# Ordering of the first RWKV sigmoid stage on ScalarE against the key normalisation on VectorE over the shared `tmp` scratch

A Trainium2 kernel in raw Bass, reviewed for correctness before it was run.

## The reference

~~~python
import math
import jax
import jax.numpy as jnp
from jax import lax
import numpy as np
D_MODEL = 1024
BATCH = 1
SEQ = 512
DEPTH = 2
DEC_BATCH = 1
DEC_SEQ = 256
PAST_LEN = 128
GRID_W = 64
HEAD_DIM = 64
D_MIX = D_MODEL
A_HEADS = 4
A_DIM = A_HEADS * HEAD_DIM
A_LORA_W = 32
A_LORA_A = 32
A_LORA_G = 64
B_HEADS = 8
B_DIM = B_HEADS * HEAD_DIM
NA_KH_MAX = 8
NA_KW = 16
C_DIM = D_MIX - A_DIM - B_DIM
C_GROUPS = C_DIM // HEAD_DIM
HY_ORDER = 2
HY_BANDS = 16
HY_EMB = 1 + 2 * HY_BANDS
HY_FF = 64
HY_FAST_DECAY_PCT = 0.3
HY_SLOW_DECAY_PCT = 1.5
HY_TARGET = 1e-2
D_FF = 2816
NORM_EPS = 1e-5
GN_EPS = 64e-5
A_COLS = 3 * A_DIM + 2 * A_LORA_W + 2 * A_LORA_A + A_LORA_G
B_COLS = 3 * B_DIM
C_COLS = (HY_ORDER + 1) * C_DIM
N_PROJ = A_COLS + B_COLS + C_COLS
kernel_name = 'hybrid_bidir_rwkv7_natten2d_hyena_encoder'
def rms_norm(x, g):
    xf = x.astype(jnp.float32)
    y = xf * lax.rsqrt(jnp.mean(xf * xf, axis=-1, keepdims=True) + NORM_EPS)
    return (y * g.astype(jnp.float32)).astype(x.dtype)
def group_rms_norm(x, g, n_groups):
    xf = x.astype(jnp.float32)
    xg = xf.reshape(xf.shape[:-1] + (n_groups, xf.shape[-1] // n_groups))
    y = xg * lax.rsqrt(jnp.mean(xg * xg, axis=-1, keepdims=True) + NORM_EPS)
    return y.reshape(xf.shape) * g.astype(jnp.float32)
def swiglu(x, w_in, w_out):
    gate, up = jnp.split(x @ w_in, 2, axis=-1)
    return (jax.nn.silu(gate) * up) @ w_out
def shift_prev(x):
    return jnp.pad(x, ((0, 0), (1, 0), (0, 0)))[:, :-1]
def shift_next(x):
    return jnp.pad(x, ((0, 0), (0, 1), (0, 0)))[:, 1:]
def wkv7_scan(r, decay, k, v, kk, a, reverse):
    bsz, _, n_h, n = r.shape
    def step(s, inp):
        r_t, w_t, k_t, v_t, kk_t, a_t = inp
        s = (s * w_t[:, :, None, :]
             - jnp.einsum('bhij,bhj->bhi', s, kk_t)[..., None] * (kk_t * a_t)[:, :, None, :]
             + v_t[..., None] * k_t[:, :, None, :])
        return s, jnp.einsum('bhij,bhj->bhi', s, r_t)
    xs = tuple(jnp.swapaxes(t, 0, 1) for t in (r, decay, k, v, kk, a))
    s0 = jnp.zeros((bsz, n_h, n, n), jnp.float32)
    _, o = lax.scan(step, s0, xs, reverse=reverse)
    return jnp.swapaxes(o, 0, 1)
def rwkv7_direction(r, decay, k, v, kk, a, r_k, ln_g, ln_b, reverse):
    o = wkv7_scan(r, decay, k, v, kk, a, reverse)
    mu = jnp.mean(o, axis=-1, keepdims=True)
    var = jnp.mean(jnp.square(o - mu), axis=-1, keepdims=True)
    o = (o - mu) * lax.rsqrt(var + GN_EPS) * ln_g + ln_b
    return o + jnp.sum(r * k * r_k, axis=-1, keepdims=True) * v
def rwkv7_mixer(p, lp):
    bsz, t_len, _ = p.shape
    p = p.astype(jnp.float32)
    p = p + lp['rwkv_mu'] * (0.5 * (shift_prev(p) + shift_next(p)) - p)
    cuts = [A_DIM, 2 * A_DIM, 3 * A_DIM, 3 * A_DIM + 2 * A_LORA_W,
            3 * A_DIM + 2 * A_LORA_W + 2 * A_LORA_A]
    r, k, v, wd, ad, gd = jnp.split(p, cuts, axis=-1)
    wd = wd.reshape(bsz, t_len, 2, A_LORA_W)
    ad = ad.reshape(bsz, t_len, 2, A_LORA_A)
    w_log = -jax.nn.softplus(-(lp['rwkv_w0'] + jnp.einsum('btdr,drc->btdc', jnp.tanh(wd), lp['rwkv_w_up']))) - 0.5
    decay = jnp.exp(-jnp.exp(w_log))
    a = jax.nn.sigmoid(lp['rwkv_a0'] + jnp.einsum('btdr,drc->btdc', ad, lp['rwkv_a_up']))
    g = jax.nn.sigmoid(gd) @ lp['rwkv_g_up']
    def heads(t):
        return t.reshape(t.shape[:-1] + (A_HEADS, HEAD_DIM))
    kk = heads(k * lp['rwkv_k_k'])
    kk = kk / jnp.maximum(jnp.sqrt(jnp.sum(kk * kk, axis=-1, keepdims=True)), 1e-12)
    k_dir = heads(k[:, :, None, :] * (1.0 + (a - 1.0) * lp['rwkv_k_a']))
    decay, a = heads(decay), heads(a)
    r, v = heads(r), heads(v)
    ln_g = lp['rwkv_ln_g'].reshape(A_HEADS, HEAD_DIM)
    ln_b = lp['rwkv_ln_b'].reshape(A_HEADS, HEAD_DIM)
    y_fwd = rwkv7_direction(r, decay[:, :, 0], k_dir[:, :, 0], v, kk, a[:, :, 0],
                            lp['rwkv_r_k'], ln_g, ln_b, False)
    y_bwd = rwkv7_direction(r, decay[:, :, 1], k_dir[:, :, 1], v, kk, a[:, :, 1],
                            lp['rwkv_r_k'], ln_g, ln_b, True)
    return (y_fwd + y_bwd).reshape(bsz, t_len, A_DIM) * g
def neighbourhood_attention(p, rpb):
    bsz, t_len, _ = p.shape
    rows = t_len // GRID_W
    kh = min(NA_KH_MAX, rows)
    q, k, v = jnp.split(p, 3, axis=-1)
    def grid(t):
        return t.reshape(bsz, rows, GRID_W, B_HEADS, HEAD_DIM)
    q = grid(q) * (HEAD_DIM ** -0.5)
    k, v = grid(k), grid(v)
    col = jnp.arange(GRID_W)
    col_start = jnp.clip(col - NA_KW // 2, 0, GRID_W - NA_KW)
    col_ok = (col[None, :] >= col_start[:, None]) & (col[None, :] < col_start[:, None] + NA_KW)
    dx_idx = jnp.clip(col[None, :] - col[:, None] + NA_KW - 1, 0, 2 * NA_KW - 2)
    def row_block(r):
        rs = jnp.clip(r - kh // 2, 0, rows - kh)
        kb = lax.dynamic_slice_in_dim(k, rs, kh, axis=1)
        vb = lax.dynamic_slice_in_dim(v, rs, kh, axis=1)
        qr = lax.dynamic_index_in_dim(q, r, axis=1, keepdims=False)
        dy_idx = rs + jnp.arange(kh) - r + NA_KH_MAX - 1
        bias = rpb[:, dy_idx[None, :, None], dx_idx[:, None, :]].astype(jnp.float32)
        s = jnp.einsum('bqhd,bkwhd->bhqkw', qr, kb).astype(jnp.float32) + bias
        s = jnp.where(col_ok[:, None, :], s, -jnp.inf)
        pr = jax.nn.softmax(s.reshape(bsz, B_HEADS, GRID_W, kh * GRID_W), axis=-1)
        pr = pr.reshape(s.shape).astype(vb.dtype)
        return jnp.einsum('bhqkw,bkwhd->bqhd', pr, vb)
    o = lax.map(row_block, jnp.arange(rows))
    return jnp.moveaxis(o, 0, 1).reshape(bsz, t_len, B_DIM)
def hyena_filters(seq_len, lp):
    f32 = jnp.float32
    t = jnp.linspace(0.0, 1.0, seq_len, dtype=f32)[:, None]
    w = 2.0 * math.pi * jnp.arange(seq_len, dtype=f32)[:, None] / seq_len
    f = jnp.linspace(1e-4, HY_BANDS - 1, HY_BANDS, dtype=f32)[None, :]
    z = jnp.concatenate([t, jnp.cos(f * w), -jnp.sin(f * w)], axis=-1)
    freq = lp['hy_sin_freq'].astype(f32)
    h = jnp.sin(freq * (z @ lp['hy_ff_w1'].astype(f32) + lp['hy_ff_b1'].astype(f32)))
    h = jnp.sin(freq * (h @ lp['hy_ff_w2'].astype(f32) + lp['hy_ff_b2'].astype(f32)))
    h = (h @ lp['hy_ff_w3'].astype(f32)).reshape(seq_len, 2, HY_ORDER, C_DIM)
    max_decay = math.log(HY_TARGET) / HY_FAST_DECAY_PCT
    min_decay = math.log(HY_TARGET) / HY_SLOW_DECAY_PCT
    deltas = jnp.linspace(min_decay, max_decay, C_DIM, dtype=f32)
    h = h * jnp.exp(-t * jnp.abs(deltas))[:, None, None, :]
    h_fwd, h_bwd = h[:, 0], h[:, 1]
    kern = jnp.concatenate([h_fwd, jnp.zeros((1, HY_ORDER, C_DIM), f32), jnp.flip(h_bwd[1:], axis=0)], axis=0)
    return kern / jnp.sum(jnp.abs(kern), axis=0, keepdims=True)
def fft_long_conv(u, kern_fft, seq_len):
    u_fft = jnp.fft.rfft(u, n=2 * seq_len, axis=1)
    return jnp.fft.irfft(u_fft * kern_fft[None], n=2 * seq_len, axis=1)[:, :seq_len]
def hyena_mixer(p, lp):
    seq_len = p.shape[1]
    cw = lp['hy_conv_w']
    p = shift_prev(p) * cw[0] + p * cw[1] + shift_next(p) * cw[2] + lp['hy_conv_b']
    v, x1, x2 = jnp.split(p.astype(jnp.float32), HY_ORDER + 1, axis=-1)
    kern_fft = jnp.fft.rfft(hyena_filters(seq_len, lp), axis=0)
    d_skip = lp['hy_bias'].astype(jnp.float32)
    z = x1 * (fft_long_conv(v, kern_fft[:, 0], seq_len) + v * d_skip[0])
    return x2 * (fft_long_conv(z, kern_fft[:, 1], seq_len) + z * d_skip[1])
def encoder_layer(x, lp):
    x = x + 0.5 * swiglu(rms_norm(x, lp['norm_ffn1']), lp['ffn1_w_in'], lp['ffn1_w_out'])
    h = rms_norm(x, lp['norm_mix'])
    proj = h @ lp['w_in']
    pa, pb, pc = jnp.split(proj, [A_COLS, A_COLS + B_COLS], axis=-1)
    ya = rwkv7_mixer(pa, lp)
    yb = group_rms_norm(neighbourhood_attention(pb, lp['na_rpb']), lp['na_out_norm'], B_HEADS)
    yc = group_rms_norm(hyena_mixer(pc, lp), lp['hy_out_norm'], C_GROUPS)
    mixed = jnp.concatenate([ya, yb, yc], axis=-1).astype(x.dtype)
    x = x + mixed @ lp['w_out']
    x = x + 0.5 * swiglu(rms_norm(x, lp['norm_ffn2']), lp['ffn2_w_in'], lp['ffn2_w_out'])
    return x
def encoder_trunk(x, params, final_norm):
    for layer in range(DEPTH):
        lp = {name: arr[layer] for name, arr in params.items()}
        x = encoder_layer(x, lp)
    return rms_norm(x, final_norm)
def setup_inputs(seed: int = 0) -> dict:
    key = jax.random.key(seed)
    ks = iter(jax.random.split(key, 40))
    f32 = jnp.float32
    L = DEPTH
    def normal(shape, scale):
        return jax.random.normal(next(ks), shape, f32) * scale
    def uniform(shape, lo, hi):
        return jax.random.uniform(next(ks), shape, f32, lo, hi)
    def gain(shape):
        return 1.0 + 0.05 * jax.random.normal(next(ks), shape, f32)
    return {
        'x_prompt': normal((BATCH, SEQ, D_MODEL), 1.0),
        'x_sample': normal((DEC_BATCH, DEC_SEQ, D_MODEL), 1.0),
        'norm_ffn1': gain((L, D_MODEL)),
        'ffn1_w_in': normal((L, D_MODEL, 2 * D_FF), D_MODEL ** -0.5),
        'ffn1_w_out': normal((L, D_FF, D_MODEL), D_FF ** -0.5),
        'norm_mix': gain((L, D_MODEL)),
        'w_in': normal((L, D_MODEL, N_PROJ), D_MODEL ** -0.5),
        'rwkv_mu': uniform((L, A_COLS), 0.0, 1.0),
        'rwkv_w0': uniform((L, 2, A_DIM), -5.0, -0.5),
        'rwkv_w_up': normal((L, 2, A_LORA_W, A_DIM), 0.5 * A_LORA_W ** -0.5),
        'rwkv_a0': normal((L, 2, A_DIM), 0.5),
        'rwkv_a_up': normal((L, 2, A_LORA_A, A_DIM), 0.5 * A_LORA_A ** -0.5),
        'rwkv_g_up': normal((L, A_LORA_G, A_DIM), A_LORA_G ** -0.5),
        'rwkv_k_k': 0.85 + normal((L, A_DIM), 0.05),
        'rwkv_k_a': 1.0 + normal((L, A_DIM), 0.05),
        'rwkv_r_k': normal((L, A_HEADS, HEAD_DIM), 0.1),
        'rwkv_ln_g': gain((L, A_DIM)),
        'rwkv_ln_b': normal((L, A_DIM), 0.02),
        'na_rpb': normal((L, B_HEADS, 2 * NA_KH_MAX - 1, 2 * NA_KW - 1), 0.1),
        'na_out_norm': gain((L, B_DIM)),
        'hy_conv_w': normal((L, 3, C_COLS), 3 ** -0.5),
        'hy_conv_b': normal((L, C_COLS), 0.02),
        'hy_ff_w1': normal((L, HY_EMB, HY_FF), HY_EMB ** -0.5),
        'hy_ff_b1': normal((L, HY_FF), 0.5),
        'hy_ff_w2': normal((L, HY_FF, HY_FF), HY_FF ** -0.5),
        'hy_ff_b2': normal((L, HY_FF), 0.5),
        'hy_ff_w3': normal((L, HY_FF, 2 * HY_ORDER * C_DIM), HY_FF ** -0.5),
        'hy_sin_freq': gain((L, HY_FF)),
        'hy_bias': normal((L, HY_ORDER, C_DIM), 0.1),
        'hy_out_norm': gain((L, C_DIM)),
        'w_out': normal((L, D_MIX, D_MODEL), D_MIX ** -0.5),
        'norm_ffn2': gain((L, D_MODEL)),
        'ffn2_w_in': normal((L, D_MODEL, 2 * D_FF), D_MODEL ** -0.5),
        'ffn2_w_out': normal((L, D_FF, D_MODEL), D_FF ** -0.5),
        'final_norm': gain((D_MODEL,)),
    }
def reference(x_prompt, x_sample, norm_ffn1, ffn1_w_in, ffn1_w_out, norm_mix, w_in,
              rwkv_mu, rwkv_w0, rwkv_w_up, rwkv_a0, rwkv_a_up, rwkv_g_up, rwkv_k_k, rwkv_k_a,
              rwkv_r_k, rwkv_ln_g, rwkv_ln_b, na_rpb, na_out_norm, hy_conv_w, hy_conv_b,
              hy_ff_w1, hy_ff_b1, hy_ff_w2, hy_ff_b2, hy_ff_w3, hy_sin_freq, hy_bias, hy_out_norm,
              w_out, norm_ffn2, ffn2_w_in, ffn2_w_out, final_norm):
    params = {
        'norm_ffn1': norm_ffn1, 'ffn1_w_in': ffn1_w_in, 'ffn1_w_out': ffn1_w_out,
        'norm_mix': norm_mix, 'w_in': w_in,
        'rwkv_mu': rwkv_mu, 'rwkv_w0': rwkv_w0, 'rwkv_w_up': rwkv_w_up, 'rwkv_a0': rwkv_a0,
        'rwkv_a_up': rwkv_a_up, 'rwkv_g_up': rwkv_g_up, 'rwkv_k_k': rwkv_k_k, 'rwkv_k_a': rwkv_k_a,
        'rwkv_r_k': rwkv_r_k, 'rwkv_ln_g': rwkv_ln_g, 'rwkv_ln_b': rwkv_ln_b,
        'na_rpb': na_rpb, 'na_out_norm': na_out_norm,
        'hy_conv_w': hy_conv_w, 'hy_conv_b': hy_conv_b, 'hy_ff_w1': hy_ff_w1, 'hy_ff_b1': hy_ff_b1,
        'hy_ff_w2': hy_ff_w2, 'hy_ff_b2': hy_ff_b2, 'hy_ff_w3': hy_ff_w3, 'hy_sin_freq': hy_sin_freq,
        'hy_bias': hy_bias, 'hy_out_norm': hy_out_norm,
        'w_out': w_out, 'norm_ffn2': norm_ffn2, 'ffn2_w_in': ffn2_w_in, 'ffn2_w_out': ffn2_w_out,
    }
    y_prompt = encoder_trunk(x_prompt, params, final_norm)
    y_sample = encoder_trunk(x_sample, params, final_norm)
    return (y_prompt, y_sample)
_drawn_inputs = setup_inputs
def setup_inputs(seed=0):
    import zlib
    import numpy as np
    out = dict(_drawn_inputs(seed))
    spreads = {}
    factors = {'rwkv_w_up': 4.124,
     'rwkv_k_k': 3.459,
     'rwkv_ln_g': 2.741,
     'rwkv_ln_b': 3.666,
     'hy_out_norm': 2.742,
     'norm_ffn2': 3.052}
    for name, (base, spread) in spreads.items():
        noise = np.random.default_rng([zlib.crc32(name.encode()), seed]).standard_normal(out[name].shape)
        drawn = base * np.exp(spread * noise) if base else spread * noise
        out[name] = jnp.asarray(drawn.astype(out[name].dtype))
    for name, factor in factors.items():
        out[name] = (out[name] * factor).astype(out[name].dtype)
    return out
~~~

## The kernel before

This version failed with a data race:

~~~text
RaceCondition: Single-core race (core 0)
WRITE(tmp_90) without proper synchronization with prior op READ(tmp_90) which is DVE instruction #437, but this WRITE is only synchronized with DVE instructions through #436.
Prior Instruction I-28193 : DVE TensorTensor wait:S[rwkv_activated]>=3 out=[dt.float32@kk_73_set+768:[[1536, 128], [1, 768]]] in=[dt.float32@tmp_90_set:[[3072, 128], [1, 768]], dt.float32@tmp_90_set+1536:[[3072, 128], [1, 768]]] op=AluOpType.mult  update:S[rwkv_vector]++1
Current Instruction I-24880 : ACT Activation wait:S[rwkv_products]>=6 out=[dt.float32@tmp_90_set:[[3072, 128], [1, 512]]] in=[dt.float32@ps_set+2048:[[4096, 128], [1, 512]], dt.float32@par_52_set+32:[[91, 128], [1, 1]], 1, 0] func=ActivationFunctionType.Sigmoid 
~~~

Parts that the change does not touch are left out, as marked.

~~~python
from contextlib import ExitStack
import numpy as np
import concourse.bass as bass
from concourse import mybir
F32 = mybir.dt.float32
F32R = mybir.dt.float32r
BF16 = mybir.dt.bfloat16
ACT = mybir.ActivationFunctionType
ALU = mybir.AluOpType
AX = mybir.AxisListType
P = 128
LAYERS = 2
D = 1024
KT = D // P
SEQ, DEC = 512, 256
T = SEQ + DEC
SEGS = [(0, SEQ), (SEQ, DEC)]
HALF = T // 2
FF = 2816
FT = FF // P
HD = 64
GRID = 64
A_DIM, B_DIM, C_DIM = 256, 512, 256
A_TILES, C_TILES, QK_TILES, V_TILES = 8, 6, 8, 4
PROJ_TILES = A_TILES + C_TILES + QK_TILES + V_TILES
OUT_TILES = D // P
FF_BLOCKS = [(0, 8), (8, 8), (16, 6)]
FF_USES = 2 * FT + len(FF_BLOCKS) * OUT_TILES
RAWS, SPLITS = 3, 4
USES = FF_USES + PROJ_TILES + OUT_TILES + FF_USES
CH = 64
CHUNKS = T // CH
HB = CHUNKS // 2
NORM_EPS, GN_EPS = 1e-5, 64e-5
DECAY_SCALE = -float(np.exp(-0.5))
TWO_PI_HI = 6.28125
TWO_PI_LO = float(2 * np.pi - 6.28125)
MAGIC = float(1.5 * 2 ** 23)
PI = 3.1415925
NEG = -1e30
PAIRS, QUADS = 4, 12
KEYS = 256
KEY_BASE = [0, 64, 192, 256, 512, 512]
V_OF = [(0, 1), (4, 5), (5, 6), (2, 3)]
V_COLUMN = [0, 16, 32, 48, 8, 24, 40]
QUAD_OF = [(hp, 4) for hp in range(PAIRS)] + [(hp, g) for hp in range(PAIRS) for g in (0, 2)]
PCOLS = [("norm_ffn1", 8), ("norm_mix", 8), ("norm_ffn2", 8), ("rwkv_mu", 8), ("rwkv_w0", 4), ("rwkv_a0", 4),
# ... lines 48 to 50 left out
POFF = {}
NPAR = 0
# ... lines 53 to 55 left out
SCOLS = [("lora", 256), ("g_up", 256)]
SOFF = {}
NSMALL = 0
# ... lines 59 to 61 left out
CCOLS = [("ident", 128), ("ones", 128), ("blk", 128), ("masks", 512), ("eye", 64), ("alt", 1), ("wf", 6)]
COFF = {}
NCONST = 0
# ... lines 65 to 67 left out
LOW_D, LOW_O, UP_D, UP_O, LOW_S, UP_S, LOW_I, UP_I = range(8)
HCOLS = [("cos", 2048), ("sin", 2048), ("decay", 1536), ("z", 768), ("altrow", 512)]
HWCOLS = [("w1", 64), ("w2", 64), ("w3", 1024), ("skip", 512)]
HWOFF = {"w1": 0, "w2": 64, "w3": 128, "skip": 1152}
NHW = 1664
HOFF = {}
NHY = 0
# ... lines 75 to 87 left out
def build(nc, xT, wa, par_d, small_d, const_d, hy_d, hw_d, bias_d, outT):
    v_rows = nc.dram_tensor("v_rows", (LAYERS, T, B_DIM), F32).ap()
    cqk = nc.dram_tensor("conv_q_k", (LAYERS, C_TILES + QK_TILES, P, T), F32).ap()
    with ExitStack() as ctx:
        def sem(name):
            return ctx.enter_context(nc.semaphore(name))
        ctx.enter_context(nc.sbuf_tensor("fence", [P, 212000], mybir.dt.uint8))
# ... lines 95 to 102 left out
        LIMIT = 229368
        TILE = 4 * T
# ... lines 105 to 115 left out
        Z = fix.at
        Z_SPLIT = Z + 2 * KT * TILE
        Z_MIXED = Z_SPLIT + 2 * SPLITS * 4 * KT * P
        Z_AFTER = Z_MIXED + OUT_TILES * TILE
# ... lines 120 to 133 left out
        rw = Region(Z_MIXED + 2 * TILE, LIMIT)
        kk = rw("kk", [P, 2, T])
        ksum = rw("ksum", [P, 2, T])
        vtok = rw("vtok", [P, 2, CHUNKS, CH])
# ... lines 138 to 145 left out
        STAGES = 3
# ... lines 147 to 158 left out
        NR = rb("NR", [P, CHUNKS, 3, CH])
        Q = rb("Q", [P, CHUNKS, 2, CH])
        M2X = rb("M2X", [P, CHUNKS, 2, CH])
        sq_a = rb("sq_a", [P, CHUNKS, CH])
        DEAD = rb.at
# ... lines 164 to 166 left out
        ALPHA, RHO, EYE, BETA = range(4)
# ... lines 168 to 175 left out
        SCB, BIASES = 3, 4
# ... lines 177 to 204 left out
        LAG = 3
        ps = ctx.enter_context(nc.psum_tensor("ps", [P, 8, 512], F32))
# ... lines 207 to 229 left out
        L = range(LAYERS)
        DI = [(d, i) for d in range(2) for i in range(2)]
        BATCH = 11
        CHAIN_AT = {0: 2, 1: 3, 2: 4, 3: 5, 4: 6, 6: 7}
        TAIL_AT = {(2, 8): ("read", 0, 0), (2, 9): ("read", 0, 1), (3, 0): ("mean", 0, 0), (3, 1): ("mean", 0, 1),
# ... lines 235 to 255 left out
        ACT_STAGES = (2, 3, 4, 5, 7, 8, 10)
# ... lines 257 to 276 left out
        def k_rv():
            out = []
            for i in range(2):
                out += [("ksq", i), ("kmax", i), ("vt", i), ("kk", i)]
            out += [("cum", 0), ("keys", 0), ("feat_ab", 0), ("feat", 0)]
            for q in range(4):
# ... lines 283 to 506 left out
        def _(pe):
# ... lines 508 to 676 left out
            def between(l, q, s):
# ... lines 678 to 698 left out
                if q == 3 and s in (4, 5):
# ... lines 700 to 703 left out
                    for f, (t0, tn) in enumerate(SEGS):
                        m = mm(bank(3 + 4 * f, tn), cs("blk"), kk[:, s - 4, t0:t0 + tn])
                    m.then_inc(*rp.inc(l, "bonus", s - 4))
                if q == 3 and s in (6, 8):
# ... lines 708 to 847 left out
                    pe.wait_ge(*hv.at(l, "dft", o, 5))
                    if o == 0:
                        for tt in range(6):
                            if tt >= 2:
                                pe.wait_ge(*hv.at(l, "inv", 0, tt - 2))
                            s, kts = (0, 4) if tt < 4 else (1, 2)
                            out = ps[:, 4 + tt % 2, 0:256]
                            for kt in range(kts):
                                mm(out, table(hcos, kt, tt), yc[:, 4 * s + kt, :], kt == 0, False)
                                mm(out, table(hsin, kt, tt), ys[:, 4 * s + kt, :], False, False)
                            mm(out, altrow[0:1, 0:P], xnyq[0:1, s, :], False, True).then_inc(*hp.inc(l, "inv", 0, tt))
                        pe.wait_ge(*hv.at(l, "inv", 0, 5))
                    else:
                        for i in range(2):
                            if i:
                                pe.wait_ge(*hv.at(l, "inv", 1, 0))
                            for s, (t0, tn) in enumerate(SEGS):
                                kts = 4 if s == 0 else 2
                                out = bank(4 + s, tn)
                                for kt in range(kts):
                                    for tab, y in ((hcos, yc), (hsin, ys)):
                                        rhs = tab[:, kt, :] if s == 0 else tab[:, kt, 0:512:2]
                                        mm(out, y[:, 4 * s + kt, P * i:P * i + P], rhs, kt == 0 and tab is hcos, False)
                                m = mm(out, xnyq[0:1, s, P * i:P * i + P], altrow[0:1, 0:tn], False, True)
                            m.then_inc(*hp.inc(l, "inv", 1, i))
                for i in range(2):
                    gnorm()
            def attention(l):
                def scores(k):
                    hp_, g0 = QUAD_OF[k]
                    n = QUADS * l + k
                    if n >= 2:
                        pe.wait_ge(s_sm, n - 1)
                    for g in (g0, g0 + 1):
                        for a in range(2):
                            r = slice(64 * a, 64 * a + 64)
                            m = mm(ps[:, 2 * (n % 2) + a, KEYS * (g - g0):KEYS * (g - g0) + KEYS],
                                   qT[r, hp_, P * g:P * g + P], kT[r, hp_, KEY_BASE[g]:KEY_BASE[g] + KEYS])
                    m.then_inc(s_sc, 1)
                def turn(k):
                    n = QUADS * l + k
                    pe.wait_ge(s_pn, n + 1)
                    for a in range(2):
                        if n:
                            pe.wait_ge(s_tc[a], n)
                        for j in range(4):
                            m = pe.transpose(ps[:, 4 + a, P * j:P * j + P],
                                             sc[:, n % SCB, 2 * a + j // 2, P * (j % 2):P * (j % 2) + P], cs("ident"))
                        m.then_inc(s_tr, 1)
                def weigh(k):
                    hp_, g0 = QUAD_OF[k]
                    n = QUADS * l + k
                    for a in range(2):
                        pe.wait_ge(s_tc[a], n + 1)
                    if n >= 2:
                        pe.wait_ge(s_pvc, n - 1)
                    if g0 < 4:
                        pe.wait_ge(s_vw, 112 * (l + 1))
                    for e in range(2):
                        for kt in range(2):
                            j = 2 * e + kt
                            for a in range(2):
                                m = mm(ps[64 * a:64 * a + 64, 6 + n % 2, P * e:P * e + P], v_of(l, 2 * hp_ + a, g0 + e, kt),
                                       pT[:, n % 2, a, P * j:P * j + P], kt == 0, kt == 1)
                    m.then_inc(s_pv, 1)
                for k in range(QUADS + 3):
                    if k < QUADS:
                        scores(k)
                    if 2 <= k < QUADS + 2:
                        turn(k - 2)
                    if k >= 3:
                        weigh(k - 3)
                for i in range(4):
                    gnorm()
            def qkv(l):
                for i in range(QK_TILES):
                    w = tile_in(use_base(l, 1) + A_TILES + C_TILES + i)
                    if i >= 2:
                        pe.wait_ge(s_qkc, 8 * l + i - 1)
                    for s, (t0, tn) in enumerate(SEGS):
                        for c in range(KT):
                            m = mm3(bank(2 * (i % 2) + s, tn), w_k(w, c), h_k(c, slice(t0, t0 + tn)), c == 0, c == KT - 1)
                    m.then_inc(s_qk, 1)
                pe.wait_ge(s_qkc, 8 * (l + 1))
                assert SPLITS == V_TILES
                for i in range(V_TILES):
                    tile_in(use_base(l, 1) + A_TILES + C_TILES + QK_TILES + i)
                for tt in range(6):
                    if tt >= 2:
                        pe.wait_ge(s_vc, 6 * l + tt - 1)
                    for c in range(KT):
                        m = mm3(bank(tt % 2).rearrange("p (j m) -> p j m", m=P), h_k(c, slice(P * tt, P * tt + P)),
                                (wh[:, :, c, :], wl[:, :, c, :]), c == 0, c == KT - 1)
                    m.then_inc(s_qk, 1)
                pe.wait_ge(s_vc, 6 * (l + 1))
            def mix_out(l):
                for m_ in range(OUT_TILES):
                    w = tile_in(use_base(l, 2) + m_)
                    for f in range(2):
                        v = 2 * m_ + f
                        if v >= 4:
                            pe.wait_ge(s_xup, x_count(l, 2) + v - 3)
                        cols = slice(f * HALF, (f + 1) * HALF)
                        for k in range(OUT_TILES):
                            if v == 0:
                                pe.wait_ge(s_m, 8 * l + k + 1)
                            m = mm3(bank(v % 4, HALF), w_k(w, k), (mh[:, k, cols], ml[:, k, cols]), k == 0, k == 7)
                        m.then_inc(s_fo, 1)
            pe.wait_ge(s_const, 16)
            for l in L:
                pe.wait_ge(s_par, 32 * (l + 1))
                ffn(l, 0)
                for i in range(A_TILES):
                    proj(l, i)
                conv_proj(l)
                qkv(l)
                rwkv(l)
                pe.wait_ge(s_ql, 48 * (l + 1))
                attention(l)
                filters(l)
                pe.wait_ge(*hv.at(l, "kern", 5))
                pe.wait_ge(s_cl, 16 * (l + 1))
                hyena(l)
                mix_out(l)
                ffn(l, 1)
            norm()
        @block.scalar
        def _(sa):
            A = sa.activation
            norms = [0]
            gns = [0]
            steps = [0]
            def inverse_root(dst, parts, bias, scale):
                for cols, src in parts:
                    m = A(dst[:, cols], src, ACT.Ln, bias=bias, scale=scale)
                m.then_inc(s_astep, 1)
                steps[0] += 1
                sa.wait_ge(s_astep, steps[0])
                return A(dst, dst, ACT.Exp, scale=-0.5)
            def use_log_exp():
                sa.preload_act_table_set("natural_log_exp_and_others")
            def halves(b):
                return [(slice(f * HALF, (f + 1) * HALF), bank(b + f, HALF)) for f in range(2)]
            split = [0]
            def split_to(n):
                while split[0] <= min(n, LAYERS * USES - 1):
                    t = split[0]
                    sa.wait_ge(s_wa[t % RAWS], 16 * (t // RAWS + 1))
                    if t >= SPLITS:
                        sa.wait_ge(*tile_used(t - SPLITS))
                    k = tile_k(t)
                    sa.copy(wh[:, t % SPLITS, 0:k, :], wring[:, t % RAWS, 0:k, :]).then_inc(s_whi, 1)
                    split[0] += 1
            def square(m, ready):
                if ready:
                    sa.wait_ge(s_xup, ready)
                if m >= 2:
                    sa.wait_ge(s_acc, 7 * norms[0] + max(m - 2, 1))
                A(sqb[:, m % 2, :], x[:, m, :], ACT.Square).then_inc(s_sq, 1)
            def high_h(gain, c, ready):
                if ready:
                    sa.wait_ge(s_xup, ready)
                A(hh[:, c, :], x[:, c, :], ACT.Copy, scale=prm(gain, c)).then_inc(s_hhi, 1)
            def x_done(gain, m, ready):
                if gain:
                    high_h(gain, m, ready)
                square(m, ready)
            def norm():
                use_log_exp()
                sa.wait_ge(s_sum, 2 * norms[0] + 2)
                inverse_root(rstd[:, :], halves(6), eps[:, 0:1], 1.0 / D).then_inc(s_root, 1)
                norms[0] += 1
            def ffn(l, f, cap):
                n = use_base(l, 3 if f else 0)
                after = ("norm_mix", ("norm_ffn1" if l + 1 < LAYERS else None))[f]
                for b, (j0, nj) in enumerate(FF_BLOCKS):
                    for j in range(j0, j0 + nj):
                        split_to(min(n + 3, cap))
                        n += 2
                        for hf_ in range(2):
                            u = (2 * l + f) * 2 * FT + 2 * j + hf_
                            sa.wait_ge(s_gate, u + 1)
                            A(silu[:, u % 2, :], silu[:, u % 2, :], ACT.Silu).then_inc(s_silu, 1)
                            if b and j == j0 and hf_ == 0:
                                sa.wait_ge(s_fo, x_count(l, f) + 16 * b)
                            sa.wait_ge(s_mul, u + 1)
                            sa.copy(ah[:, j - j0, hf_ * HALF:(hf_ + 1) * HALF], gated[:, u % 2, :]).then_inc(s_ahi, 1)
                    for m in range(OUT_TILES):
                        split_to(min(n + 2, cap))
                        n += 1
                        if b == 2 and m == 0 and after == "norm_ffn1":
                            sa.wait_ge(s_par, 32 * (l + 2))
                        if b == 2 and m:
                            x_done(after, m - 1, x_count(l, f) + 32 + 2 * m)
                x_done(after, OUT_TILES - 1, x_count(l, f) + 48)
            def sigmoids(l, q):
                d, i = divmod(q, 2)
                sa.wait_ge(*rp.at(l, "lora", q, 1))
                if q:
                    sa.wait_ge(*rv.at(l, "feat", q - 1))
                w0, a0 = prm("rwkv_w0", q), prm("rwkv_a0", q)
                for f, (t0, tn) in enumerate(SEGS):
                    wb, ab = lora_banks(q, f)
                    A(tmp[:, 0, t0:t0 + tn], bank(wb, tn), ACT.Sigmoid, bias=w0)
                    m = A(tmp[:, 1, t0:t0 + tn], bank(ab, tn), ACT.Sigmoid, bias=a0)
                m.then_inc(*ra_.inc(l, "sig", q))
            def exps(l, q):
                use_log_exp()
                sa.wait_ge(*rv.at(l, "cum", q))
                A(tmp[:, 0, :], tmp[:, 0, :], ACT.Exp).then_inc(*ra_.inc(l, "expE", q))
                A(tmp[:, 3, :], tmp[:, 2, :], ACT.Exp).then_inc(*ra_.inc(l, "expL", q))
                sa.wait_ge(*ra_.at(l, "expL", q))
                A(tmp[:, 2, :], tmp[:, 2, :], ACT.Exp, scale=-1.0).then_inc(*ra_.inc(l, "expN", q))
            def batch(l, q, s, f):
                k, o, i, d = (l, "b", q), 4 * f, q % 2, q // 2
                h = slice(f * HB, (f + 1) * HB)
                def minus(dst, src):
                    return A(dst, src, ACT.Copy, scale=-1.0)
                sa.wait_ge(*rp.at(*k, s, f))
                if s == 2:
                    m = minus(NR[:, h, 2, :], units(o + 2))
                elif s == 3:
                    m = sa.copy(sq_c[:, h, :], units(o + 1))
                elif s == 4:
                    m = sa.copy(sq_b[:, h, :], units(o + 2))
                elif s == 5:
                    m = sa.copy(sq_c[:, h, :], units(o + 1))
                elif s == 7:
                    w = third_units(o)
                    sa.copy(by_bank(sq_a[:, h, :], 3), w[:, :, :, 0, :])
                    for a in range(2):
                        m = sa.copy(by_bank(Q[:, h, a, :], 3), w[:, :, :, 1 + a, :])
                elif s == 8:
                    m = sa.copy(sq_c[:, h, :], units(o))
                else:
                    m = sa.copy(half_cols(olocal[d], i, f), units(o + 3))
                m.then_inc(*ra_.inc(*k, s, f))
            def osq(l, d, i):
                sa.wait_ge(*rv.at(l, "ocen", d, i))
                A(tmp[:, 2 * i, :], olocal[d][:, i, :, :].rearrange("p c t -> p (c t)"), ACT.Square)\
                    .then_inc(*ra_.inc(l, "osq", d, i))
            def oroot(l, d, i, *banks):
                sa.wait_ge(*rp.at(l, "var", d, i))
                parts = [(slice(f * HALF, (f + 1) * HALF), bank(banks[f], HALF)) for f in range(2)]
                inverse_root(tmp[:, 2 * i + 1, :], parts, eps[:, 1:2], 1.0).then_inc(*ra_.inc(l, "oroot", d, i))
            def kroot(l, i):
                if i == 0:
                    use_log_exp()
                sa.wait_ge(*rv.at(l, "kmax", i))
                inverse_root(tmp[:, 2, :], [(slice(0, T), tmp[:, 2, :])], eps[:, 2:3], float(HD))\
                    .then_inc(*ra_.inc(l, "kroot", i))
            def conv_proj(l, cap):
                for i in range(C_TILES):
                    split_to(min(use_base(l, 1) + A_TILES + i + 2, cap))
                    if i == 0:
                        sa.wait_ge(s_mixd, 14 * l + A_TILES)
                        A(pa[0:64, 7, :], pa[0:64, 7, :], ACT.Sigmoid)
                        A(pa[0:64, 6, :], pa[0:64, 6, :], ACT.Tanh).then_inc(*ra_.inc(l, "tanh"))
                        sa.wait_ge(s_rtp, l + 1)
                        sa.copy(rtok[:, :], ps[:, 7, 0:6]).then_inc(s_rt, 1)
                    if i in (1, 3):
                        kroot(l, i // 2)
            def rwkv(l):
                for q in range(4):
                    for s in range(BATCH):
                        for f in range(2):
                            if s in ACT_STAGES:
                                batch(l, q, s, f)
                            if f == 0 and q == 3 and s in (0, 1):
                                osq(l, 0, s)
                            if f == 0 and q == 3 and s in (2, 3):
                                oroot(l, 0, s - 2, 3, 7)
                        if s == 5 and q < 3:
                            sigmoids(l, q + 1)
                        if s == 7 and q < 3:
                            exps(l, q + 1)
                        if q == 3 and s in (6, 8):
                            i = (s - 6) // 2
                            sa.wait_ge(*rp.at(l, "gate", i))
                            for f, (t0, tn) in enumerate(SEGS):
                                m = sa.copy(kk[:, i, t0:t0 + tn], bank(3 + 4 * f, tn))
                            m.then_inc(*ra_.inc(l, "gate", i))
                for i in range(2):
                    osq(l, 1, i)
                for i in range(2):
                    oroot(l, 1, i, 2 * i, 2 * i + 1)
            def gn(tile):
                n = gns[0]
                if n > 1:
                    sa.wait_ge(s_g4, n - 1)
                A(sqb[:, n % 2, :], mixed[:, tile, :], ACT.Square).then_inc(s_g1, 1)
                gns[0] += 1
            def gn_root(n):
                sa.wait_ge(s_g2, n + 1)
                inverse_root(sqb[:, n % 2, :], halves(2 * (n % 2)), eps[:, 0:1], 1.0).then_inc(s_g3, 1)
            def filters(l):
                sa.wait_ge(*hp.at(l, "f1"))
                sa.copy(skipb[:, :], bank(2)).then_inc(*ha.inc(l, "skip"))
                for n in (1, 2):
                    sa.wait_ge(*hv.at(l, f"a{n}"))
                    A(h1[0:64, :], arg[0:64, :], ACT.Sin).then_inc(*ha.inc(l, f"s{n}"))
                for p in range(6):
                    sa.wait_ge(*hv.at(l, "win", p))
                    if p:
                        sa.wait_ge(*hp.at(l, "fabs", p - 1))
                    A(af[:, :], hf[:, :], ACT.Abs)
                    A(ab[:, :], hb[:, :], ACT.Abs).then_inc(*ha.inc(l, "abs", p))
            def qkv(l, cap):
                for i in range(QK_TILES):
                    split_to(min(use_base(l, 1) + A_TILES + C_TILES + i + 2, cap))
                    if i == 0:
                        sigmoids(l, 0)
                    if i == 2:
                        exps(l, 0)
                split_to(cap)
                sa.wait_ge(s_rt, l + 1)
                sa.wait_ge(s_mixd, 14 * (l + 1))
                for tt in range(6):
                    sa.wait_ge(s_qk, 14 * l + 8 + tt + 1)
                    if tt > 1:
                        sa.wait_ge(s_vst[tt % 2], 48 * l + 16 * (tt // 2))
                    A(vst[:, tt % 2, :], bank(tt % 2), ACT.Copy, scale=rtok[:, tt:tt + 1]).then_inc(s_vc, 1)
            def attention(l):
                def exps(k):
                    n = QUADS * l + k
                    b = n % SCB
                    sa.wait_ge(s_sm, n + 1)
                    for u in range(4):
                        m = A(sc[:, b, u, :], sc[:, b, u, :], ACT.Exp, bias=nmax[:, b, u:u + 1], accum_out=ssum[:, b, u:u + 1])
                    m.then_inc(s_pr, 1)
                def turned(k):
                    n = QUADS * l + k
                    sa.wait_ge(s_tr, 2 * n + 2)
                    sa.copy(pT[:, n % 2, 1, :], bank(5)).then_inc(s_tc[1], 1)
                def weighed(k):
                    hp_, g0 = QUAD_OF[k]
                    n = QUADS * l + k
                    rows = 8 if g0 < 4 else 4
                    sa.wait_ge(s_pv, n + 1)
                    sa.copy(quad_columns(mixed[:, 2 + hp_, :], g0), columns(ps[:, 6 + n % 2, 0:256], rows)).then_inc(s_pvc, 1)
                for k in range(QUADS + 3):
                    if k < QUADS:
                        exps(k)
                    if 2 <= k < QUADS + 2:
                        turned(k - 2)
                    if k >= 3:
                        weighed(k - 3)
            def high_mixed(l, tiles):
                for k in tiles:
                    sa.copy(mh[:, k, :], mixed[:, k, :]).then_inc(s_mhi, 1)
            def mix_out(l):
                sa.wait_ge(s_g4, 6 * (l + 1))
                last = use_base(l, 2)
                for k in range(OUT_TILES):
                    if k == 1:
                        split_to(last)
                    high_mixed(l, [k])
                for m in range(OUT_TILES):
                    split_to(last + m + 2)
                    if m:
                        x_done("norm_ffn2", m - 1, x_count(l, 2) + 2 * m)
                x_done("norm_ffn2", OUT_TILES - 1, x_count(l, 2) + 16)
            sa.wait_ge(s_eps, 1)
            split_to(0)
            sa.wait_ge(s_par, 32)
            for c in range(KT):
                if c % 4 == 0:
                    sa.wait_ge(s_x[c // 4], 16)
                high_h("norm_ffn1", c, 0)
            split_to(1)
            for m in range(OUT_TILES):
                square(m, 0)
            for l in L:
                cap_b = use_base(l, 2) - 1
                norm()
                ffn(l, 0, cap_b)
                norm()
                for i in range(A_TILES):
                    split_to(min(use_base(l, 1) + i + 2, cap_b))
                conv_proj(l, cap_b)
                qkv(l, cap_b)
                rwkv(l)
                sa.wait_ge(*rv.at(l, "done", 1))
                use_log_exp()
                attention(l)
                sa.wait_ge(s_pvc, QUADS * (l + 1))
                for i in range(4):
                    gn(2 + i)
                    if i:
                        gn_root(6 * l + i - 1)
                gn_root(6 * l + 3)
                sa.wait_ge(s_g4, 6 * l + 4)
                filters(l)
                use_log_exp()
                for i in range(2):
                    sa.wait_ge(*hv.at(l, "inv", 1, i))
                    gn(6 + i)
                    gn_root(6 * l + 4 + i)
                mix_out(l)
                norm()
                ffn(l, 1, LAYERS * USES)
            norm()
        @block.vector
        def _(ve):
# ... lines 1252 to 1254 left out
            TT, TS, STT = ve.tensor_tensor, ve.tensor_scalar, ve.scalar_tensor_tensor
            M, AD, SU = ALU.mult, ALU.add, ALU.subtract
# ... lines 1257 to 1385 left out
            def batch(l, q, s, f):
# ... lines 1387 to 1390 left out
                X = M2X[:, h, 1, :]
# ... lines 1392 to 1447 left out
            def keys(l, q):
# ... lines 1449 to 1456 left out
                if q == 0:
                    ve.wait_ge(s_clear, l + 1)
                TT(feat[q % 2][:, :, BETA, :], by_chunk(kk[:, i, :]), by_chunk(tmp[:, 1, :]), M).then_inc(*rv.inc(l, "keys", q))
            def features(l, q, second):
                d, i = divmod(q, 2)
                F = feat[q % 2]
                if not second:
                    ve.wait_ge(*rv.at(l, "keys", q))
                    ve.wait_ge(*ra_.at(l, "expE", q))
                    TT(F[:, :, ALPHA, :], by_chunk(kk[:, i, :]), by_chunk(tmp[:, 0, :]), M)
                    ve.wait_ge(*ra_.at(l, "expN", q))
                    TT(F[:, :, BETA, :], F[:, :, BETA, :], by_chunk(tmp[:, 2, :]), M).then_inc(*rv.inc(l, "feat_ab", q))
# ... lines 1469 to 1488 left out
            def key_norm(l, i):
                ve.wait_ge(*ra_.at(l, "kroot", i))
                TT(kk[:, i, :], tmp[:, 0, :], tmp[:, 2, :], M).then_inc(*rv.inc(l, "kk", i))
                ve.wait_ge(*rv.at(l, "kk", i))
            def first_state(l, d):
                ve.wait_ge(*rv.at(l, "b", 2 * d + 1, BATCH - 1, 1))
# ... lines 1495 to 1537 left out
            def rwkv(l):
                for n in range(C_TILES + QK_TILES - STAGES, C_TILES + QK_TILES):
                    ve.wait_ge(*stored(l, n))
                for q in range(4):
                    for s in range(BATCH):
# ... lines 1543 to 1558 left out
                        if q == 3 and s in (2, 3):
                            STT(kk[:, s - 2, :], pa[:, s - 2, :], prm("rwkv_r_k", s - 2), ksum[:, s - 2, :], M, M)\
                                .then_inc(*rv.inc(l, "rk", s - 2))
                        if q == 3 and s in (4, 5):
# ... lines 1563 to 1579 left out
                for i in range(2):
                    ve.wait_ge(*rv.at(l, "onorm", 1, i))
                    ve.wait_ge(*ra_.at(l, "gate", i))
                    TT(mixed[:, i, :], mixed[:, i, :], kk[:, i, :], M).then_inc(*rv.inc(l, "done", i))
            def gn(tile, gain, c):
                ve.wait_ge(s_g3, gns[0] + 1)
# ... lines 1586 to 1884 left out
def kernel(**inputs):
# ... lines 1886 to 1889 left out
    args = [nc.dram_tensor(n, v.shape, mybir.dt.from_np(v.dtype), kind="ExternalInput").ap() for n, v in arrays.items()]
    args.append(nc.dram_tensor("outT", (P, KT, T), F32, kind="ExternalOutput").ap())
# ... lines 1892 to 1896 left out
~~~

## The change

The RWKV scratch `tmp` serves the key normalisation first and the decay and `a` sigmoids of the four (direction, tile) passes afterwards. Passes 1 to 3 already wait for the previous pass's features before ScalarE overwrites `tmp`. The change gives pass 0 its own predecessor: ScalarE waits until VectorE has produced the second normalised key tile, `kk[:, 1, :]`, and only then writes the sigmoids into `tmp[:, 0]` and `tmp[:, 1]`. This closes the reported write-after-read race and leaves the early placement of `sigmoids(l, 0)` in `qkv` unchanged.

~~~diff
--- before.py
+++ after.py
@@ -1044,8 +1044,10 @@
                 d, i = divmod(q, 2)
                 sa.wait_ge(*rp.at(l, "lora", q, 1))
                 if q:
                     sa.wait_ge(*rv.at(l, "feat", q - 1))
+                else:
+                    sa.wait_ge(*rv.at(l, "kk", 1))
                 w0, a0 = prm("rwkv_w0", q), prm("rwkv_a0", q)
                 for f, (t0, tn) in enumerate(SEGS):
                     wb, ab = lora_banks(q, f)
                     A(tmp[:, 0, t0:t0 + tn], bank(wb, tn), ACT.Sigmoid, bias=w0)
~~~

## The check

The check is the build for the chip, then a run in the instruction-level simulator with its race detector on. The run must end, and the outputs must be finite and agree with the reference within bounds. The ways it can end:

A. it passes
B. a data race: two accesses to the same memory (SBUF, PSUM or DRAM) that nothing orders, a PSUM bank conflict among them
C. a semaphore race: a wait that different increments can meet, or an increment or clear that is not ordered with a wait and can change what the wait sees
D. deadlock or hang: instructions wait on each other for ever, whether the build finds the cycle, the simulator stops, or the run times out
E. NaN or inf turns up in an output or on the way
F. wrong values: finite, but they differ from the reference by more than the check allows
G. a read of memory that was never written or still holds another tile's data, or an access out of bounds
H. the build refuses the kernel: no space, an operand or instruction that the hardware rules do not allow, or a check of the builder such as low-precision accumulation
I. the chip stops the program with an error

## The review, before the run

**The reported pair.** The reader is VectorE #437, with output `kk_73_set+768` and inputs at `tmp` offsets 0 and 1536. With T = 768 this is `TT(kk[:, i, :], tmp[:, 0, :], tmp[:, 2, :], M)` for i = 1. The writer is `A(tmp[:, 0, t0:t0 + tn], bank(wb, tn), ACT.Sigmoid, bias=w0)` for q = 0, first segment, reading PSUM offset 2048, which is bank 4. The new `sa.wait_ge(*rv.at(l, "kk", 1))` names the increment carried by #437 itself (`update:S[rwkv_vector]++1`). It therefore covers completion of the read.

**Count.** `k_rv` begins with ksq, kmax, vt, kk for i = 0 and then for i = 1, so `kk, 1` is the eighth step of a layer. The old run was ordered through #436, one instruction short. PE's `lora` waits on `vt, 1`, the seventh step, but that wait is in hidden lines. `key_norm` already uses `rv.at(l, "kk", i)`, so the key exists. Every increment of this counter in view is on VectorE, in program order.

**Deadlock.** The wait puts ScalarE behind VectorE #437, which waits for `rwkv_activated >= 3`: tanh, kroot 0, kroot 1. ScalarE issues all three in `conv_proj` (i = 0, 1, 3), before `qkv` calls `sigmoids(l, 0)` at i = 0. The old report also shows #437 executing before the sigmoid, so #437 and everything ahead of it on VectorE do not need the sigmoid or later ScalarE work. Layer 1 runs the same order with shifted counts. No cycle is visible.

**Rest of `tmp` in pass 0.**
- `tmp[:, 1]`: any VectorE use up to #437 is covered by the new wait. PE reads issued before `lora` are covered by `rp.at(l, "lora", q, 1)`.
- `tmp[:, 2]`: the second kroot waits for `kmax, 1`, which follows `kk, 0` on VectorE. Pass 0's sigmoid does not touch it.
- `tmp[:, 2]` and `tmp[:, 3]` in `exps` come after `cum, 0`. `expL` reads slice 2, and its completion is awaited before the in-place `expN`.

**Passes 1 to 3.** They keep `rv.at(l, "feat", q - 1)`, which follows `cum`, `keys` and `feat_ab` in the listed order, so the earlier reads of all four slices are covered.

**Reuse in the forward tail.** `osq(l, 0, s)` writes `tmp[:, 0]` and `tmp[:, 2]` in pass 3 after `ocen`. Features of pass 3 must precede PE's pass 3 batches, so their reads should be over. The exact VectorE position of `ocen` is hidden.

**`kk` as scratch.** VectorE writes `rk` after its own feature reads. PE reads it for `bonus`, and ScalarE overwrites it only after `rp.at(l, "gate", i)`, later in PE order than bonus i. This looks sound.

**PSUM.** The Trainium skill's PSUM page treats accesses by two engines to one bank and quadrant as a collision. During `qkv` PE uses banks 0 to 3 for q and k and banks 0 and 1 for v. The reported sigmoid reads bank 4. The other `lora_banks` are not in view, and the change moves no bank.

**Attention and numerics.** Scores wait for `s_sm`, transposes for `s_tc`, weighted sums for `s_pvc`, with counts carried as `QUADS * l + k`. The change only adds ordering, so arithmetic, shapes and operand rules are untouched.

**Least trust.** The old run stopped in layer 0 at this sigmoid, so it proves nothing about later code. The early `cum`, `keys` and `features` of pass 0 appear to run on VectorE before `rwkv` waits for the last three `stored` stages. If `feat[0]` shared bytes with a staging buffer, a second race would follow. The allocations that would settle this are left out. Layer 1's first reuse of the region after hyena is the other unseen place.

Chances: A 0.60, B 0.22, C 0.03, D 0.05, E 0.01, F 0.05, G 0.02, H 0.01, I 0.01.

Forecast: A

## The result

The version failed with a data race.

~~~text
PsumBankConflict: PSUM bank conflict (core 0): Activation READ(ps) and the earlier PE WRITE(ps) both use PSUM bank 0, partitions 0-31, and nothing orders them: the earlier instruction is PE instruction #6657 and engine Activation is only synchronized with PE instructions through #6652. Two engines may not access one 2048-byte PSUM bank within the same 32-partition quadrant at the same time, reads included and whether or not their bytes overlap (here partitions 0-127 on PE and 0-127 on Activation): the bank is one single-ported RAM per partition and the hardware does not arbitrate. On trn2 the NEFF runs to completion and NRT reports TRAINIUM_NC_ERROR_TYPE_PSUM_COLLISION (NRT_EXEC_COMPLETED_WITH_ERR, code 1004), a colliding read can return corrupted data and a colliding Activation or DVE write is mostly dropped; measured for every pairing of a PE write, an Activation read or write and a DVE read or write in one block, clean across quadrants and across banks. Order the two with a semaphore wait, or put them on different banks. (neuron-cc's scheduler fences such pairs, in a pass concourse does not run; Tile serializes the accesses to each PSUM bank.)
Prior Instruction I-8198 :  PE Matmult out=[dt.float32@ps_set+256:[[4096, 128], [1, 256]]] in=[dt.float32@kT_109_set+512:[[3072, 64], [1, 256]], dt.float32@qT_108_set+640:[[3072, 64], [1, 128]]] start_tensor_calc=True stop_tensor_calc=True tile_size=(64, 128) tile_position=(0, 0) 
Current Instruction I-25125 : ACT Activation wait:S[rwkv_products]>=127 out=[dt.float32@tmp_90_set+768:[[3072, 128], [1, 384]]] in=[dt.float32@ps_set:[[4096, 128], [1, 384]], dt.float32@eps_54_set+1:[[3, 128], [1, 1]], 1, 0] func=ActivationFunctionType.Ln 
~~~

## The repair

A later version passed the same check. Against the failing version:

~~~diff
--- before.py
+++ after.py
@@ -956,18 +956,19 @@
             pe.wait_ge(s_const, 16)
             for l in L:
                 pe.wait_ge(s_par, 32 * (l + 1))
                 ffn(l, 0)
                 for i in range(A_TILES):
                     proj(l, i)
                 conv_proj(l)
                 qkv(l)
                 rwkv(l)
+                pe.wait_ge(*ra_.at(l, "oroot", 1, 1))
                 pe.wait_ge(s_ql, 48 * (l + 1))
                 attention(l)
                 filters(l)
                 pe.wait_ge(*hv.at(l, "kern", 5))
                 pe.wait_ge(s_cl, 16 * (l + 1))
                 hyena(l)
                 mix_out(l)
                 ffn(l, 1)
             norm()
~~~

## Why

**The two instructions.** The reader writes `tmp` offset 768, which is slice 1, and reads 384 columns of bank 0 with bias `eps[:, 1:2]` and function Ln. That is the first half of `oroot(l, 1, i, 2 * i, 2 * i + 1)` with i = 0. Its destination is `tmp[:, 2 * i + 1, :]`, and its banks are 0 and 1. It runs at the tail of ScalarE's `rwkv(l)`.

The writer is a scores matmul of `attention(l)`. The operand `qT` offset 640 is P·5, so g = 5. The operand `kT` offset 512 is `KEY_BASE[5]` with head pair 0, and row tile (0, 0) gives a = 0. That is k = 0, since `QUAD_OF[0]` is (0, 4). Its output, bank 2·(n % 2) + a = 0 at column 256, matches `ps_set+256`.

**Layer.** `rp` keys named in the printed code are 56 batch products, four `lora`, four `var`, two `bonus` and two `gate`. That makes at least 68 counts per layer. Layer 1's `var, 1, 0` would stand at 135 or more, so a wait for 127 belongs to layer 0 if the counter runs on across layers.

**Why nothing orders them.** After `rwkv(l)` PE passes only `pe.wait_ge(s_ql, 48 * (l + 1))`, which, judging by the report, does not order PE behind ScalarE's read. Inside `scores`, the line `if n >= 2:` gives quads 0 and 1 of layer 0 no wait at all. In `oroot`, ScalarE waits for PE only through `sa.wait_ge(*rp.at(l, "var", d, i))`, the direction that says the variance is ready. Nothing in view tells PE, before the first scores, that the variance has been read.

The message agrees: ScalarE is ordered with PE through #6652, and the score matmul is #6657. One consistent reading is two matmuls for `var, 1, 1`, then (g, a) = (4, 0), (4, 1) and (5, 0). The first two are an inference.

**Same hole in the other places.**
- Quad 1 writes banks 2 and 3, which `oroot(l, 1, 1, 2, 3)` reads.
- In layer 1, n = 12 and 13 wait for `s_sm` ≥ 11 and ≥ 12. ScalarE's last `exps` of layer 0 already needs `s_sm` ≥ 12, so both waits are met by old increments.

The run stopped before either of these could be reported.

**More than a bank conflict.** The g = 4 and g = 5 scores cover columns 0–511 of bank 0. The variance occupies columns 0–383. The scores can therefore overwrite values that Ln has not yet read.

**The reviewed change.** It did its own job: the run went past the q = 0 sigmoid and reached the end of layer 0's RWKV stage. The missing order was in the code already, hidden behind the earlier abort.

**The repair.** The single added line, `pe.wait_ge(*ra_.at(l, "oroot", 1, 1))`, holds PE before `attention(l)`. That increment sits on the Exp of the second `inverse_root`. The Exp is issued only after `sa.wait_ge(s_astep, steps[0])`, so both Ln reads of banks 2 and 3 are complete. The first `oroot`, with banks 0 and 1, precedes it in ScalarE order and has its own `s_astep` wait. All four banks that quads 0 and 1 write are released, in both layers.

It adds no cycle. `oroot, 1, 1` needs PE's `var, 1, 1`, which PE issues before the new wait. This is a true ordering and not a silencing, and the version that differs only by it passed.

**Not settled.** Which PE instructions #6653 and #6654 are, and how wrong the output would have been with the check off (not run).

## On a chip

It can fail there. The Trainium skill's PSUM page reports that a TensorE write and a ScalarE read on one bank and quadrant, if they meet in time, raise `PSUM_COLLISION` and mostly give the reader wrong data. By the code's own column ranges the scores could also replace the variance before Ln reads it; whether the timing on a chip would bring the two together was not run.

## The review in hindsight

The step that went wrong is "Scores wait for `s_sm`, transposes for `s_tc`, weighted sums for `s_pvc`, with counts carried as `QUADS * l + k`." It took the wait as present on every trip. The line `if n >= 2:` leaves out quads 0 and 1 of layer 0. In layer 1 the thresholds are 11 and 12, and layer 0 has already supplied 12.

The bank check covered only `qkv`, and closed with "the change moves no bank". The printed ScalarE tail `oroot(l, 1, i, 2 * i, 2 * i + 1)` reads banks 0 to 3. The printed `scores` writes banks 0 to 3 for k = 0 and 1. The main PE sequence puts only the `s_ql` wait between `rwkv(l)` and `attention(l)`. Listing the last readers of those banks against the first writers of the next phase would have shown the missing release.

The trace of the changed wait was right, and so was the remark that the old run "proves nothing about later code". The review then placed its least trust on `feat[0]` and layer 1's region reuse, not on the next phase's first PSUM writes.

## What to carry to other kernels

When a change clears the first reported race, treat all code after the old stopping point as unchecked and look for the next race there. At each phase boundary, list each engine's last access, read or write, to every PSUM bank in the old phase and each engine's first access in the new one, and find the wait that orders each pair on different engines. Work out ring waits of the form `if n >= 2` for the first trips of every layer: they may be absent, or already met by the previous layer's increments.
